# A change to a kernel

A Trainium2 kernel in raw Bass. Each change is traced through the code before it is run; then its result is given, and at the end why.

## The inputs

From the reference program:

~~~python
D_MODEL = 1024
BATCH = 1
SEQ = 512
DEPTH = 1
CHUNK = 64
Q_BLOCK = 128
TOKEN_BLOCK = 128
EPS = 1e-6
SB_HEADS = 8
SB_HEAD_DIM = 64
SB_WIDTH = SB_HEADS * SB_HEAD_DIM
MLA_HEADS = 8
MLA_NOPE_DIM = 64
MLA_ROPE_DIM = 32
MLA_QK_DIM = MLA_NOPE_DIM + MLA_ROPE_DIM
MLA_V_DIM = 64
MLA_Q_RANK = 384
MLA_KV_RANK = 256
MLA_WIDTH = MLA_HEADS * MLA_V_DIM
ROPE_THETA = 10000.0
MIX_WIDTH = SB_WIDTH + MLA_WIDTH
IN_SPLITS = (SB_WIDTH, 2 * SB_WIDTH, 3 * SB_WIDTH,
             3 * SB_WIDTH + MLA_Q_RANK,
             3 * SB_WIDTH + MLA_Q_RANK + MLA_KV_RANK)
IN_PROJ_WIDTH = 3 * SB_WIDTH + MLA_Q_RANK + MLA_KV_RANK + MLA_ROPE_DIM
PEER_HEADS = 8
PEER_N_KEYS = 128
PEER_N_EXPERTS = PEER_N_KEYS * PEER_N_KEYS
PEER_KEY_DIM = 256
PEER_HALF_DIM = PEER_KEY_DIM // 2
PEER_TOPK = 16
HEAD_DIM = 64
N_HEADS = D_MODEL // HEAD_DIM
ML_HEADS = N_HEADS // 4
FOX_HEADS = (N_HEADS - ML_HEADS) // 2
MOBA_HEADS = N_HEADS - ML_HEADS - FOX_HEADS
FOX_W = FOX_HEADS * HEAD_DIM
def setup_inputs(seed=0):
    out = dict(first_inputs(seed))
    for name, value in second_inputs(seed + 1).items():
        if name != "x":
            out[name + "_2"] = value
    return out
def setup_inputs(seed=0):
    import zlib
    import numpy as np
    out = dict(_drawn_inputs(seed))
    spreads = {}
    factors = {'attn_norm': 2.718,
     'cq_norm': 5.819,
     'ckv_norm': 3.772,
     'q_norm': 5.11,
     'k_norm': 5.144,
     'sb_out_norm': 5.322,
     'mla_out_norm': 5.332,
     'ffn_norm': 8.0,
     'peer_w_q': 5.248,
     'peer_sub_keys': 5.24,
     'peer_u': 5.77,
     'peer_v': 5.215,
     'b_ada_2': 7.261,
     'norm1_g_2': 8.0,
     'norm2_g_2': 22.819,
     'fox_f_bias_2': 25.389,
     'fox_q_g_2': 23.049,
     'fox_k_g_2': 25.532,
     'ml_conv_b_2': 64.0,
     'ml_i_bias_2': 64.0,
     'ml_f_bias_2': 43.493,
     'ml_h_g_2': 64.0,
     'moba_q_g_2': 24.601,
     'moba_k_g_2': 22.799,
     'ml_conv_w_2': 6.075}
    for name, (base, spread) in spreads.items():
        noise = np.random.default_rng([zlib.crc32(name.encode()), seed]).standard_normal(out[name].shape)
        drawn = base * np.exp(spread * noise) if base else spread * noise
        out[name] = __import__('jax').numpy.asarray(drawn.astype(out[name].dtype))
    for name, factor in factors.items():
        out[name] = (out[name] * factor).astype(out[name].dtype)
    return out
~~~

## The kernel

This version passes the check below. Parts that the changes do not touch are left out, as marked.

~~~python
from contextlib import ExitStack
import math
import numpy as np
import concourse.bass as bass
import concourse.mybir as mybir
F32 = mybir.dt.float32
F32R = mybir.dt.float32r
BF16 = mybir.dt.bfloat16
I32 = mybir.dt.int32
U32 = mybir.dt.uint32
ALU = mybir.AluOpType
ACT = mybir.ActivationFunctionType
AX = mybir.AxisListType.X
ds = bass.ds
P = 128
T = 512
TB = T // P
D = 1024
KD = D // P
EPS = 1e-6
MASKED = -1e30
SB_H, HD = 8, 64
SB_W = SB_H * HD
MLA_H, NOPE, ROPE, MLA_QK, MLA_V = 8, 64, 32, 96, 64
Q_RANK, KV_RANK = 384, 256
IN1 = 3 * SB_W + Q_RANK + KV_RANK + ROPE
CQ0, CKV0, KPE0 = 3 * SB_W, 3 * SB_W + Q_RANK, 3 * SB_W + Q_RANK + KV_RANK
CHUNK = 64
PH, PK, PN, PD = 8, 16, 128, 128
# ... lines 30 to 43 left out
def program(nc, a, out):
    with ExitStack() as ctx:
# ... lines 46 to 52 left out
        psum = [ctx.enter_context(nc.psum_tensor(f"bank{i}", [P, 512], F32)) for i in range(2)]
# ... lines 54 to 58 left out
        hT, hT_r = sb_twin("hT", [P, KD, T])
        ident = sb("ident", [P, P])
# ... lines 61 to 69 left out
        cos = sb("cos", [P, TB, ROPE // 2])
        sin = sb("sin", [P, TB, ROPE // 2])
        GQ, GK = 2, 2 + SM_H
# ... lines 73 to 76 left out
        stat = sb("stat", [P, 2, TB])
        rstd = sb("rstd", [P, 2, TB])
# ... lines 79 to 81 left out
        def view(start, *dims, of=None):
            n = math.prod(dims)
            assert start + n <= ARENA, (start, dims)
            ap = arena[:, start:start + n] if of is None else of[:, :]
            if len(dims) == 2:
                ap = ap.rearrange("p (a b) -> p a b", b=dims[1])
            if len(dims) == 3:
                ap = ap.rearrange("p (a b c) -> p a b c", b=dims[1], c=dims[2])
            return ap
# ... lines 91 to 102 left out
        def col(name, k):
            return vec[:, place[name][0] + k:place[name][0] + k + 1]
        def split(dve, value, high, low):
            nc.vector.tensor_copy(high, value)
            dve.drain()
            return nc.vector.tensor_tensor(low, value, high.bitcast(F32), ALU.subtract)
# ... lines 109 to 125 left out
        def norm_T(tag, src, segments, dst, dstT, gain_cols=None, shift_cols=None, gain_row=None,
# ... lines 127 to 133 left out
            with nc.Block() as block:
# ... lines 135 to 143 left out
                def _(act):
                    act.preload_act_table_set("natural_log_exp_and_others")
                    for tb in tbs[:nt // 2]:
                        if ready:
                            ready(act, tb)
                        for s, (c0, w) in enumerate(segments):
                            nc.scalar.activation((dst if scratch is None else scratch)[:, tb, c0:c0 + w],
                                                 src[:, tb, c0:c0 + w], ACT.Square,
                                                 accum_out=stat[:, s, tb:tb + 1]).then_inc(squared, 1)
# ... lines 153 to 155 left out
                    nc.scalar.activation(rstd[:, 0:ns, t], stat[:, 0:ns, t], ACT.Exp,
                                         scale=-0.5).then_inc(rstd_ready, 1)
# ... lines 158 to 168 left out
                def _(dve):
                    for tb in tbs[nt // 2:]:
                        if ready:
                            ready(dve, tb)
                        for s, (c0, w) in enumerate(segments):
                            i = src[:, tb, c0:c0 + w]
                            nc.vector.scalar_tensor_tensor(out=(dst if scratch is None else scratch)[:, tb, c0:c0 + w],
                                                           in0=i, scalar=1.0, in1=i, op0=ALU.mult, op1=ALU.mult,
                                                           accum_out=stat[:, s, tb:tb + 1])
# ... lines 178 to 213 left out
        def attention(tag, kind, heads, K, scratch, stage, q_gain, k_gain, v, dst, mask, kbias=None,
# ... lines 215 to 236 left out
            with nc.Block() as block:
# ... lines 238 to 346 left out
                def _(act):
# ... lines 348 to 350 left out
                    def prepare(h):
                        if stage:
                            act.wait_ge(q_turned, h + 1)
                            act.wait_ge(scores, TB * h)
                            if q_gain is None:
                                nc.scalar.activation(qT[0:K, :], q_ps[0:K, :], ACT.Copy,
                                                     scale=float(HD) ** -0.5).then_inc(q_ready, 1)
                            else:
                                nc.scalar.activation(qT[0:K, :], q_ps[0:K, :], ACT.Copy,
                                                     scale=q_gain(h)).then_inc(q_ready, 1)
                        else:
                            act.wait_ge(scores, TB * h)
                            nc.scalar.activation(qT[0:K, :], qk_T(h)[0], ACT.Copy,
                                                 scale=float(HD) ** -0.5).then_inc(q_ready, 1)
                    def block_of(h, tb):
                        n, b = width(tb), tb % AHEAD
                        s = s_ps[b][:, 0:n]
                        if kind == "softmax":
                            act.wait_ge(ready_for_exp, TB * h + tb + 1)
                            act.wait_ge(turned, TB * h + tb + 1)
                            nc.scalar.activation(probs[:, b, 0:n], s, ACT.Exp, bias=peak[:, tb:tb + 1],
                                                 accum_out=total[:, tb:tb + 1]).then_inc(probs_ready, 1)
                        elif kind == "mlstm":
                            act.wait_ge(scores, TB * h + tb + 1)
                            act.wait_ge(probs_ready, TB * h + tb + 1)
                            nc.scalar.activation(work[:, b, 0:n], decay_ps[b][:, 0:n], ACT.Exp,
                                                 bias=decay[1](tb, h)).then_inc(half, 1)
                        else:
# ... lines 379 to 382 left out
                            nc.scalar.activation(work[:, b, 0:n], work[:, b, 0:n], ACT.Exp, scale=-1.0)
                            act.drain()
                            nc.scalar.activation(work[:, b, 0:n], work[:, b, 0:n], ACT.Ln,
                                                 bias=1.0).then_inc(half, 1)
                    def finish(h, tb):
# ... lines 388 to 390 left out
                        nc.scalar.activation(probs[:, tb % 2, 0:n], work[:, AHEAD + tb, 0:n],
                                             ACT.Exp).then_inc(probs_ready, 1)
# ... lines 393 to 425 left out
                def _(dve):
# ... lines 427 to 448 left out
                    def first(h, tb):
# ... lines 450 to 455 left out
                        elif kind == "mlstm":
                            dve.wait_ge(half, TB * h + tb + 1)
                            dve.wait_ge(turned, TB * h + tb + 1)
                            nc.vector.scalar_tensor_tensor(out=probs[:, b, 0:n], in0=s, scalar=1.0, in1=work[:, b, 0:n],
                                                           op0=ALU.mult, op1=ALU.mult,
                                                           accum_out=total[:, tb:tb + 1]).then_inc(probs_ready, 1)
                        else:
# ... lines 463 to 470 left out
                            nc.vector.tensor_tensor(work[:, AHEAD + b, 0:n], s, work[:, AHEAD + b, 0:n],
                                                    ALU.subtract).then_inc(ready_for_exp, 1)
# ... lines 473 to 477 left out
                    def third(h, tb):
                        dve.wait_ge(summed, TB * h + tb + 3)
                        o = o_ps[tb % 2][:, 0:HD]
                        if kind == "stick":
                            nc.vector.tensor_copy(dst(tb, h), o).then_inc(stored, 1)
# ... lines 483 to 491 left out
                        nc.vector.tensor_scalar(dst(tb, h), o, recip[:, tb:tb + 1], None, ALU.mult).then_inc(stored, 1)
                    def head(h, last):
                        if deep:
# ... lines 495 to 498 left out
                            for tb in range(1, TB):
                                second(h, tb)
                                if not last:
                                    first(h + 1, tb - 1)
                                third(h, tb)
                            if not last:
                                first(h + 1, 3)
                            return
                        second(h, 0)
                        first(h, 2)
# ... lines 509 to 512 left out
                        first(h, 3)
                        third(h, 1)
                        second(h, 2)
                        if not last:
                            first(h + 1, 0)
                        second(h, 3)
                        third(h, 2)
                        if not last:
                            first(h + 1, 1)
# ... lines 522 to 524 left out
                    for tb in range(AHEAD):
                        first(0, tb)
                    with dve.Fori(0, heads - 1) as h:
                        head(h, False)
                    head(heads - 1, True)
        R = 6
        GT = 2 * P
        U_RING, V_RING, DIAG, Q_T, SC = 0, R * D, 2 * R * D, 2 * R * D + R * P, 2 * R * D + R * P + 2 * GT
        W_Q = SC + 2 * PH * 2 * PN
        KEYS_T = W_Q + KD * 2 * PD
        TK = KEYS_T + 2 * PH * PN
        PROJ_SB = TK + 1740
        Q_UP = PROJ_SB + TB * 3 * SB_W
        K_FULL = Q_UP + TB * MLA_H * MLA_QK
# ... lines 539 to 545 stand in the diff
        proj_sb, proj_lat = view(PROJ_SB, TB, 3 * SB_W), view(SC, TB, LAT_W)
        w_uq, w_ukv = view(W_Q, Q_RANK // P, MLA_H * MLA_QK), view(W_Q + 2304, KV_RANK // P, MLA_H * (NOPE + MLA_V))
        assert W_Q + 2304 + 2048 <= PROJ_SB
        pe_gain_q, pe_gain_k = view(37900, ROPE), view(37932, ROPE)
        ffn_gain = sb("ffn_gain", [P, D])
        ang = view(TK + 1280, 6, TB * ROPE // 2)
        assert TK + 1280 + 6 * TB * ROPE // 2 <= PROJ_SB
        pos_i = sb("pos_i", [TB, P], I32)
        pos_rows = sb("pos_rows", [TB, P])
        pos_f = sb("pos_f", [P, TB])
        inv_freq = sb("inv_freq", [P, ROPE // 2])
        bias_row, bias_cols = sb("bias_row", [1, 2, 16]), sb("bias_cols", [P, 2])
# ... lines 558 to 561 left out
        w_in_all = a["w_in"][0].rearrange("(k p) n -> p k n", p=P)
        def load_w_in(sync, i):
            c0, n = in_tiles[i]
            sync.dma_start(w_in[i], w_in_all[:, :, c0:c0 + n]).then_inc(w_in_loaded[i % 2], 16)
        vec_loaded, vec_zeroed = sem("vec_loaded"), sem("vec_zeroed")
        pos_loaded, pos_float, pos_turned, gain_loaded = sem("pos_loaded"), sem("pos_float"), sem("pos_turned"), sem("gain_loaded")
        const_ready, vec_turned, vec_ready = sem("const_ready"), sem("vec_turned"), sem("vec_ready")
        angles = sem("angles")
# ... lines 570 to 575 left out
        ADA_TILE = 512
        ADA_TILES = 6 * D // ADA_TILE
# ... lines 578 to 580 left out
        assert DIAG + 1024 <= SC and TK + 1280 <= PROJ_SB
        ADA_EARLY = 8
        ada_w = [view((Q_UP if t < ADA_EARLY else ADA0) + t % 2 * KD * ADA_TILE, KD, ADA_TILE) for t in range(ADA_TILES)]
        assert ADA0 + 2 * KD * ADA_TILE <= DIAG and Q_UP + 2 * KD * ADA_TILE <= 37900
# ... lines 585 to 588 left out
        def load_ada(sync, t):
            if t % ADA_EARLY >= 2:
                sync.wait_ge(ada_used, t - 1)
            sync.dma_start(ada_w[t], w_ada[:, :, t * ADA_TILE:(t + 1) * ADA_TILE]).then_inc(ada_loaded[t % 2], 16)
# ... lines 593 to 601 left out
                                                     op0=ALU.mult, op1=ALU.add)
            ins.then_inc(ada_used, 1)
        def ada_turn(pe, t):
            pe.wait_ge(ada_used, t + 1)
            for c in range(CHUNKS):
                n = t * CHUNKS + c
                ins = nc.tensor.matmul(ada_ps[:, n:n + 1], ada_sum[t % 4][:, c * P:(c + 1) * P], ones[:, 0:1],
                                       start=True, stop=True)
            ins.then_inc(ada_turned, 1)
        in_summed, in_copied, w_in_split = sem("in_summed"), sem("in_copied"), sem("w_in_split")
        n1_squared, n1_mean, n1_rstd, n1_normed, n1_turned, n1_copied = norm_sems
        w_first_loaded, h_split, silu_ready = attention_sems[0:3]
# ... lines 614 to 619 stand in the diff
            nc.vector.tensor_tensor(whole[0], pos_f[:, :].unsqueeze(2).to_broadcast([P, TB, n]),
                                    inv_freq[:, :].unsqueeze(1).to_broadcast([P, TB, n]), ALU.mult)
            for i, (quarter, shift) in enumerate(((0.0, 0.0), (0.25, math.pi / 2))):
                t, r = ang[:, 1 + i, :], ang[:, 3 + i, :]
                dve.drain()
                nc.vector.tensor_scalar(t, ang[:, 0, :], 1 / TWO_PI, quarter, ALU.mult, ALU.add)
                dve.drain()
                nc.vector.tensor_scalar(t, t, TO_INT, TO_INT, ALU.add, ALU.subtract)
                dve.drain()
                nc.vector.scalar_tensor_tensor(out=r, in0=t, scalar=-TURN[0], in1=ang[:, 0, :], op0=ALU.mult,
                                               op1=ALU.add)
                for part in TURN[1:]:
                    dve.drain()
                    nc.vector.scalar_tensor_tensor(out=r, in0=t, scalar=-part, in1=r, op0=ALU.mult, op1=ALU.add)
                dve.drain()
                nc.vector.tensor_scalar(r, r, shift, 3.1415925, ALU.add, ALU.min)
                dve.drain()
                nc.vector.tensor_scalar(r, r, -3.1415925, None, ALU.max).then_inc(angles, 1)
        def small_gain_cols(dve):
            nc.vector.tensor_scalar(gains[0:NOPE, 0:1], small[0:NOPE, 0:1], MLA_QK ** -0.5, None, ALU.mult)
            nc.vector.memset(gains[NOPE:MLA_QK, 0:1], MLA_QK ** -0.5)
            nc.vector.tensor_copy(gains[0:NOPE, 1:2], small[0:NOPE, 1:2])
            nc.vector.memset(gains[NOPE:MLA_QK, 1:2], 1.0)
            for c0, n, g, scale in ((GQ, FOX_H, 2, HD ** -0.5), (GQ + FOX_H, MOBA_H, 4, HD ** -0.5),
                                    (GK, FOX_H, 3, 1.0), (GK + FOX_H, MOBA_H, 5, 1.0)):
                nc.vector.tensor_scalar(gains[0:HD, c0:c0 + n], small[0:HD, g:g + 1].to_broadcast([HD, n]),
                                        scale, None, ALU.mult)
        with nc.Block() as block:
            @block.sync
            def _(sync):
# ... lines 650 to 652 left out
                c0, n = in_tiles[0]
                sync.dma_start(w_in[0][:, 0:KH, :], w_in_all[:, 0:KH, c0:c0 + n]).then_inc(w_first_loaded, 16)
# ... lines 655 to 663 left out
                for i, (name, n) in enumerate(small_gains):
                    sync.dma_start(small_rows[i:i + 1, 0:n], a[name]).then_inc(vec_loaded, 16)
                c0, n = in_tiles[0]
                sync.dma_start(w_in[0][:, KH:KD, :], w_in_all[:, KH:KD, c0:c0 + n]).then_inc(w_in_loaded[0], 16)
                load_w_in(sync, 1)
                for t in range(2):
                    load_ada(sync, t)
# ... lines 671 to 673 left out
                for i in range(2, 6):
                    sync.wait_ge(in_summed, TB * (i - 1))
                    load_w_in(sync, i)
                    for t in ADA_AT[i]:
                        load_ada(sync, t)
# ... lines 679 to 682 left out
            def _(pool):
                nc.gpsimd.memset(vec_rows[:, :], 0.0).then_inc(vec_zeroed, 1)
                nc.gpsimd.memset(small_rows[:, :], 0.0).then_inc(vec_zeroed, 1)
                nc.gpsimd.memset(ident[:, :], 0.0)
# ... lines 687 to 693 left out
                for m in (ident, ident_bf):
# ... lines 695 to 708 left out
                pool.drain().then_inc(const_ready, 1)
            @block.tensor
            def _(pe):
                pe.wait_ge(const_ready, 1)
                for i in range(2):
                    nc.tensor.transpose(psum[7][0:SM_H, BIAS_AT + i:BIAS_AT + i + 1], bias_row[0:1, i, 0:SM_H], ident[0:1, 0:1])
                pe.wait_ge(pos_float, 1)
                nc.tensor.transpose(psum[7][:, POS_AT:POS_AT + TB], pos_rows[:, :], ident[0:TB, 0:TB])
                pe.wait_ge(vec_loaded, 16 * (len(pieces) + len(small_gains)))
                nc.tensor.transpose(psum[7][:, VEC_AT:VEC_AT + P], vec_rows[:, :], ident[:, :])
                nc.tensor.transpose(psum[7][:, SMALL_AT:SMALL_AT + 8], small_rows[:, :], ident[0:8, 0:8]).then_inc(vec_turned, 1)
                pe.wait_ge(n1_normed, TB)
                for k in range(KD):
                    if k >= 4:
                        pe.wait_ge(n1_copied, k - 3)
                    for tb in range(TB):
                        ins = nc.tensor.transpose(psum[k % 4][:, tb * P:(tb + 1) * P], rows[:, tb, k * P:(k + 1) * P],
                                                  ident[:, :])
                    ins.then_inc(n1_turned, 1)
                pe.wait_ge(n1_copied, KH + 1)
                for i, (_, n) in enumerate(in_tiles):
                    parts = w_in_hi[i % 2][n], w_in_lo[i % 2][n]
                    pe.wait_ge(w_in_split, i + 2 if i else 1)
                    for tb in range(TB):
                        m = TB * i + tb
                        if m >= 7:
                            pe.wait_ge(in_copied, m - 6)
                        for k in range(KD):
                            if m == 0:
                                pe.wait_ge(h_split, k + 1)
                                if k == KH:
                                    pe.wait_ge(w_in_split, 2)
# ... lines 741 to 748 stand in the diff
                for tb in (1, 3):
                    act.wait_ge(x_loaded[tb], 16)
                    nc.scalar.activation(rows[:, tb, :], x[:, tb, :], ACT.Square,
                                         accum_out=stat[:, 0, tb:tb + 1]).then_inc(n1_squared, 1)
                act.wait_ge(n1_mean, 1)
                nc.scalar.activation(stat[:, 0, :], stat[:, 0, :], ACT.Ln)
                act.drain()
                nc.scalar.activation(rstd[:, 0, :], stat[:, 0, :], ACT.Exp, scale=-0.5).then_inc(n1_rstd, 1)
                act.wait_ge(vec_ready, 1)
                for k in range(KD):
                    act.wait_ge(n1_turned, k + 1)
# ... lines 760 to 776 stand in the diff
                    dve.wait_ge(x_loaded[tb], 16)
                    nc.vector.scalar_tensor_tensor(out=rows[:, tb, :], in0=x[:, tb, :], scalar=1.0, in1=x[:, tb, :],
                                                   op0=ALU.mult, op1=ALU.mult, accum_out=stat[:, 0, tb:tb + 1])
                dve.wait_ge(pos_loaded, 16)
                nc.vector.tensor_copy(pos_rows[:, :], pos_i[:, :]).then_inc(pos_float, 1)
                dve.drain()
                dve.wait_ge(n1_squared, 2)
                nc.vector.tensor_scalar(stat[:, 0, :], stat[:, 0, :], 1.0 / D, EPS, ALU.mult, ALU.add).then_inc(n1_mean, 1)
                dve.wait_ge(n1_rstd, 1)
                for tb in range(TB):
                    nc.vector.tensor_scalar(rows[:, tb, :], x[:, tb, :], rstd[:, 0, tb:tb + 1], None,
                                            ALU.mult).then_inc(n1_normed, 1)
                dve.wait_ge(vec_turned, 1)
                nc.vector.tensor_copy(vec[:, :], psum[7][:, VEC_AT:VEC_AT + P]).then_inc(vec_ready, 1)
                nc.vector.tensor_copy(bias_cols[0:SM_H, :], psum[7][0:SM_H, BIAS_AT:BIAS_AT + 2])
                nc.vector.tensor_copy(small[:, :], psum[7][:, SMALL_AT:SMALL_AT + 8])
# ... lines 793 to 806 stand in the diff
                        if i >= 2:
                            dve.wait_ge(in_summed, TB * (i - 1))
# ... lines 809 to 820 stand in the diff
        rows_flat = rows[:, :, :].rearrange("p b d -> p (b d)")
        squares_q = rows_flat[:, 0:3072].rearrange("p (n d) -> p n d", d=MLA_QK)
        q_pe = rows_flat[:, 3072:4096].rearrange("p (n d) -> p n d", d=ROPE)
        squares_k = hT_flat[:, 0:2048].rearrange("p (n d) -> p n d", d=NOPE)
        t_pe = rows_flat[:, 2048:3072].rearrange("p (i n) -> p i n", i=4)
        k_pe, u_pe, pe_rot = view(0, TB, ROPE), view(128, 4, TB * ROPE // 2), view(384, TB, ROPE)
        ss_q, ss_k, ss_pe = view(512, TB * MLA_H), view(544, TB * MLA_H), view(576, TB)
        pe_junk = view(580, TB, ROPE)
        rms_q, rms_k = view(708, TB * MLA_H), view(740, TB * MLA_H)
# ... lines 830 to 847 stand in the diff
                ada_weigh(dve, t)
        def up_pe(pe):
            pe.wait_ge(up_loaded, 32)
            for i, (w, n) in enumerate(up_tiles):
                k0, kt = (0, KQ) if i < 2 else (KQ, KKV)
                for tb in range(TB):
                    m = TB * i + tb
                    if m >= 6:
                        pe.wait_ge(up_copied, m - 5)
                    for k in range(kt):
                        ins = nc.tensor.matmul(psum[m % 6][:, 0:n], hT[:, k0 + k, tb * P:(tb + 1) * P],
                                               w[:, k, :], start=(k == 0), stop=(k == kt - 1))
                    ins.then_inc(up_summed, 1)
            for t in range(ADA_EARLY, ADA_TILES):
                ada_turn(pe, t)
        def up_act(act):
            for i, (_, n) in enumerate(up_tiles):
                for tb in range(TB):
                    m = TB * i + tb
                    act.wait_ge(up_summed, m + 1)
                    if i < 2:
                        nc.scalar.copy(q_up[:, tb, i * 384:(i + 1) * 384], psum[m % 6][:, 0:n]).then_inc(up_copied, 1)
                        continue
                    if m == 2 * TB:
                        act.drain()
                        nc.scalar.activation(squares_q, q_heads, ACT.Square).then_inc(squared, 1)
# ... lines 874 to 877 left out
                    nc.scalar.copy(k_of[:, h0:h0 + 4, 0:NOPE], heads[:, :, 0:NOPE])
                    nc.scalar.copy(v_of[:, h0:h0 + 4, :], heads[:, :, NOPE:]).then_inc(up_copied, 1)
        squared, rms_mean, rms_ready = sem("squared"), sem("rms_mean"), sem("rms_ready")
        keys_turned = sem("keys_turned")
        heads_scaled, keys_roped, keys_copied = angles, in_copied, w_in_split
# ... lines 883 to 886 left out
        def turn_keys(pe, g):
            pe.wait_ge(keys_loaded, 16)
            after(pe, keys_copied, g)
            for i in range(4):
                ins = nc.tensor.transpose(psum[6][:, i * PN:(i + 1) * PN], key_rows[:, 4 * g + i, :], ident[:, :])
            ins.then_inc(keys_turned, 1)
        def copy_keys(act, g):
            act.wait_ge(keys_turned, g + 1)
            nc.scalar.copy(keysT[:, 4 * g:4 * g + 4, :].rearrange("p a b -> p (a b)"), psum[6][:, :]).then_inc(keys_copied, 1)
        def square_k(act):
            nc.scalar.activation(squares_k, k_heads[:, :, 0:NOPE], ACT.Square)
            for tb in range(TB):
                ins = nc.scalar.activation(pe_junk[:, tb, :], proj_lat[:, tb, KPE:KPE + ROPE], ACT.Square,
                                           accum_out=ss_pe[:, tb:tb + 1])
            ins.then_inc(squared, 1)
        def root_heads(act, i):
            ss, rms = ((ss_q, rms_q), (ss_k, rms_k))[i]
            act.wait_ge(rms_mean, i + 1)
            nc.scalar.activation(ss, ss, ACT.Ln)
            act.drain()
            nc.scalar.activation(rms, ss, ACT.Exp, scale=-0.5).then_inc(rms_ready, 1)
        def sum_q(dve):
# ... lines 909 to 911 left out
            nc.vector.tensor_scalar(ss_q, ss_q, 1.0 / MLA_QK, EPS, ALU.mult, ALU.add).then_inc(rms_mean, 1)
        def sum_k(dve):
# ... lines 914 to 919 left out
            nc.vector.tensor_scalar(ss_k, ss_k, 1.0 / MLA_QK, EPS, ALU.mult, ALU.add).then_inc(rms_mean, 1)
        def turn_q_places(dve, g):
# ... lines 922 to 927 left out
            c = cos[:, b, :].unsqueeze(2).to_broadcast([P, 2, MLA_H, HALF])
            s = sin[:, b, :].unsqueeze(2).to_broadcast([P, 2, MLA_H, HALF])
# ... lines 930 to 932 left out
        def add_q_places(dve, g):
# ... lines 934 to 936 left out
            nc.vector.tensor_tensor(q[:, :, NOPE:NOPE + HALF], flat[0], flat[1], ALU.subtract)
# ... lines 938 to 948 left out
        def rope_k(pool):
            nc.gpsimd.tensor_tensor(k_pe, proj_lat[:, :, KPE:KPE + ROPE],
# ... lines 951 to 954 left out
            for o, u, w in zip(t, (x1, x2, x1, x2), (cos, sin, sin, cos)):
                nc.gpsimd.tensor_tensor(o, u, w[:, :, :], ALU.mult)
            pool.drain()
            nc.gpsimd.tensor_tensor(pe_rot[:, :, 0:HALF], t[0], t[1], ALU.subtract)
# ... lines 959 to 972 left out
        opening_sems = [vec_zeroed, const_ready, pos_float, pos_turned, vec_turned, vec_ready]
# ... lines 974 to 1002 left out
        def turn_q(p, pe, head):
            kind, h, _, _, _ = head_bufs(p, head)
            K = MLA_QK if kind else HD
# ... lines 1006 to 1015 left out
        def turn_k(p, pe, head):
            kind, h, _, _, _ = head_bufs(p, head)
            K = MLA_QK if kind else HD
# ... lines 1019 to 1028 left out
        def copy_q(p, act, head):
            kind, h, n, qT, _ = head_bufs(p, head)
            K = MLA_QK if kind else HD
# ... lines 1032 to 1034 left out
            nc.scalar.activation(qT[0:K, :], p.q_ps[0:K, 0:GT], ACT.Copy,
                                 scale=gains[0:K, 0:1] if kind else float(HD) ** -0.5).then_inc(q_ready, 1)
        def copy_k(p, engine, copy, head):
            kind, h, n, _, kT = head_bufs(p, head)
            K = MLA_QK if kind else HD
# ... lines 1040 to 1045 left out
            else:
                copy(kT[0:K, :], p.k_ps[0:K, 0:p.n_max]).then_inc(k_ready, 1)
# ... lines 1048 to 1058 left out
        def log_one_plus(p, act, u):
# ... lines 1060 to 1069 left out
            nc.scalar.activation(o, o, ACT.Ln, bias=1.0).then_inc(logged, 1)
        def before_exp(p, dve, u):
# ... lines 1072 to 1086 left out
            nc.vector.tensor_tensor(p.work1[:, 0:n], s, p.work1[:, 0:n], ALU.subtract).then_inc(ready_for_exp, 1)
        def exponents(p, act, u):
# ... lines 1089 to 1091 left out
            if kind:
                after(act, stored, u - 1)
                nc.scalar.activation(p.probs[:, 0:n], p.s_ps[u % len(p.s_ps)][:, 0:n], ACT.Exp, bias=peak[:, u % 2:u % 2 + 1],
                                     accum_out=total[:, u % 2:u % 2 + 1]).then_inc(probs_ready, 1)
            else:
                nc.scalar.activation(p.probs[:, 0:n], p.work1[:, 0:n], ACT.Exp).then_inc(probs_ready, 1)
# ... lines 1098 to 1106 left out
        def copy_probs(p, engine, copy, u):
# ... lines 1108 to 1110 left out
            copy(p.probsT[:, 0:n], p.t_ps[:, 0:n]).then_inc(turned_out, 1)
# ... lines 1112 to 1121 left out
        def store_out(p, engine, copy, u):
# ... lines 1123 to 1130 left out
            else:
                copy(rows[:, tb, h * HD:(h + 1) * HD], p.o_ps).then_inc(stored, 1)
# ... lines 1133 to 1201 left out
        def query_at(Q, late=False):
# ... lines 1203 to 1213 left out
        def out_projection(tag, w, w_parts, order, loaded, gate_row=None):
            split_w, summed = sem(tag + "split"), sem(tag + "summed")
            with nc.Block() as block:
# ... lines 1217 to 1228 left out
                def _(dve):
                    dve.wait_ge(loaded, 16)
                    for k in range(KD):
# ... lines 1232 to 1234 left out
                        split(dve, w[:, order[k], :], *[part[:, order[k], :] for part in w_parts]).then_inc(split_w, 1)
# ... lines 1236 to 1241 left out
        def o1_step(pe, g, banks, tb, k, w, at=None):
# ... lines 1243 to 1254 left out
        def add_bias(dve):
            dve.wait_ge(ada_turned, ADA_TILES)
            c0, n = place["b_ada_2"]
            nc.vector.tensor_tensor(mod[:, :], ada_ps[:, 0:n], vec[:, c0:c0 + n], ALU.add)
            dve.drain()
            for i, (norm, scale0) in enumerate((("norm1_g_2", SC1), ("norm2_g_2", SC2))):
                c0, n = place[norm]
# ... lines 1262 to 1307 left out
        LAST = (STEPS - 1) * PK
# ... lines 1309 to 1353 left out
        def copy_query(act, n):
# ... lines 1355 to 1357 left out
            nc.scalar.copy(q_T[:, :, t], qs_ps[:, :].rearrange("p (c t) -> p c t", t=GT)[:, :, t]).then_inc(q_copied, 1)
# ... lines 1359 to 1388 left out
        late = hT_flat[:, 2048:4096]
# ... lines 1390 to 1392 left out
        def n5_act(act, tb):
            nc.scalar.activation(stat[:, 0, tb:tb + 1], stat[:, 0, tb:tb + 1], ACT.Ln)
            act.drain()
            nc.scalar.activation(rstd[:, 0, tb:tb + 1], stat[:, 0, tb:tb + 1], ACT.Exp, scale=-0.5).then_inc(b_rstd, 1)
        def n5_mean(dve, tb):
            nc.vector.tensor_scalar(stat[:, 0, tb:tb + 1], stat[:, 0, tb:tb + 1], 1.0 / D, EPS, ALU.mult, ALU.add).then_inc(b_mean, 1)
        def n5_scale(dve, tb):
            nc.vector.tensor_scalar(rows[:, tb, :], x[:, tb, :], rstd[:, 0, tb:tb + 1], None, ALU.mult).then_inc(b_normed, 1)
# ... lines 1401 to 1447 left out
        def load_w_2(sync, t):
# ... lines 1449 to 1454 left out
            c0, n = TILES_2[t]
            sync.dma_start(loaded_2(t), w_in_2[:, :, c0:c0 + n + GATES_WITH.get(t, 0)]).then_inc(w_2_loaded[t % 2], 16)
# ... lines 1457 to 1477 left out
        def rms_square(act, g, i):
            act.drain()
            after(act, r2_summed, 2 * g + i)
            nc.scalar.activation(squares_of[g].rearrange("p n d -> p (n d)"), proj2_of[g][:, i, 0:SM_QK],
                                 ACT.Square).then_inc(r2_squared, 1)
# ... lines 1483 to 1490 left out
        def rms_exp(act, g):
# ... lines 1492 to 1495 left out
            nc.scalar.activation(both, both, ACT.Exp, scale=-0.5).then_inc(r2_ready, 1)
# ... lines 1497 to 1505 left out
        def gates_log(act, g):
# ... lines 1507 to 1512 left out
            nc.scalar.activation(t[0:NG, :], t[0:NG, :], ACT.Ln, bias=1.0).then_inc(g2_log, 1)
# ... lines 1514 to 1532 left out
        def gates_floor(act, g):
            o = gate_of[g].floor[MF:MF + ML_H, g * GT:(g + 1) * GT]
            act.wait_ge(g2_done, g + 1)
            nc.scalar.activation(o, o, ACT.Exp, scale=-1.0).then_inc(g2_floor, 1)
# ... lines 1537 to 1573 left out
        def gate_square(act, g):
            act.wait_ge(stored, (3 + g) * UNITS)
            nc.scalar.activation(ml_sq_of[g].rearrange("p (b h) d -> p b (h d)", b=2), rows[:, 2 * g:2 * g + 2, SM_W:],
                                 ACT.Square).then_inc(y2_squared, 1)
        def gate_reduce(dve, g):
# ... lines 1579 to 1581 left out
            nc.vector.tensor_scalar(ml_ss, ml_ss, 1.0 / HD, EPS, ALU.mult, ALU.add).then_inc(y2_mean, 1)
        def gate_rms(act, g):
# ... lines 1584 to 1586 left out
            nc.scalar.activation(ml_ss, ml_ss, ACT.Exp, scale=-0.5).then_inc(y2_rms, 1)
# ... lines 1588 to 1608 left out
        def o2_copy(act, g, k):
            act.wait_ge(y2_turned, KD * g + k + 1)
            nc.scalar.copy(hT_of[g][:, k, :], psum[4 + k % 4][:, 0:GT]).then_inc(y2_copied, 1)
# ... lines 1612 to 1658 left out
        def copy_q2(p, act, h):
            act.wait_ge(k_turned if p.o_beside_s else q_turned, p.H0 + h + 1)
            act.wait_ge(scored, p.U0 + 2 * (h - len(p.qT)) + 2 if h >= len(p.qT) else p.U0)
            nc.scalar.activation(p.qT[h % len(p.qT)][0:HD, :], p.q_ps[0:HD, 0:GT], ACT.Copy,
                                 scale=gains[0:HD, GQ + h:GQ + h + 1]).then_inc(q_ready, 1)
# ... lines 1664 to 1716 left out
        def before_exp2(p, dve, u):
# ... lines 1718 to 1726 left out
            nc.vector.scalar_tensor_tensor(out=p.probs[u % 2][:, 0:n], in0=s, scalar=HD ** -0.5, in1=p.work0[:, 0:n],
                                           op0=ALU.mult, op1=ALU.mult,
                                           accum_out=total2[:, u % 4:u % 4 + 1]).then_inc(ready_for_exp, 1)
        def exponents2(p, act, u):
            h, tb, n, ml = unit2(p, u)
            if not ml:
# ... lines 1733 to 1735 left out
                nc.scalar.activation(p.probs[u % 2][:, 0:n], p.s_ps[u % 2][:, 0:n], ACT.Exp, bias=peak[:, u % 2:u % 2 + 1],
                                     accum_out=total2[:, u % 4:u % 4 + 1]).then_inc(probs_ready, 1)
# ... lines 1738 to 1747 left out
        def copy_probs2(p, engine, copy, u):
# ... lines 1749 to 1751 left out
            copy(p.probsT[:, 0:n], p.t_ps[:, 0:n]).then_inc(turned_out, 1)
# ... lines 1753 to 1860 left out
        def block2_act(act, slot):
            if slot in (0, 1):
                act.wait_ge(y_added, slot + 1)
                nc.scalar.activation(rows[:, slot, :], x[:, slot, :], ACT.Square,
                                     accum_out=stat[:, 0, slot:slot + 1]).then_inc(b_squared, 1)
            if slot == 3:
# ... lines 1867 to 1869 left out
                nc.scalar.activation(rstd[:, 0, 0:2], stat[:, 0, 0:2], ACT.Exp, scale=-0.5).then_inc(b_rstd, 1)
# ... lines 1871 to 1882 left out
            if 0 <= t < 8 and k == 4:
                act.wait_ge(in2_part, t + 1)
                nc.scalar.copy(proj2_dst(0, t)[:, 0, :], in2_bank(t, 0)[:, 0:TILES_2[t][1]]).then_inc(in2_half, 1)
            t -= 1
            if 0 <= t < 10 and k == 0:
                act.wait_ge(in2_summed, t + 1)
                if t < 8:
                    nc.scalar.copy(proj2_dst(0, t)[:, 1, :], in2_bank(t, 1)[:, 0:TILES_2[t][1]]).then_inc(in2_copied, 1)
# ... lines 1891 to 1929 left out
        def block2_dve(dve, slot):
            if slot == 2:
                dve.wait_ge(b_squared, 8)
                nc.vector.tensor_scalar(stat[:, 0, 0:2], stat[:, 0, 0:2], 1.0 / D, EPS, ALU.mult, ALU.add).then_inc(b_mean, 1)
            if slot in (4, 5):
                b = slot - 4
                dve.wait_ge(b_rstd, 3)
                nc.vector.tensor_scalar(rows[:, b, :], x[:, b, :], rstd[:, 0, b:b + 1], None, ALU.mult).then_inc(b_normed, 1)
# ... lines 1938 to 1990 left out
        def load_b(sync, i):
# ... lines 1992 to 1996 left out
            c0, n = TILES_2[t]
            sync.dma_start(raw_b(i).rearrange("p (k n) -> p k n", n=n), w_in_2[:, :, c0:c0 + n]).then_inc(w_2_loaded[i % 2], 16)
# ... lines 1999 to 2001 left out
        def share_exp(act, s):
            act.wait_ge(best_ready, s + 1)
            nc.scalar.activation(best_exp, best, ACT.Exp, bias=best_neg, accum_out=best_sum).then_inc(exp_done, 1)
# ... lines 2005 to 2054 left out
        def opening_act(act):
            act.wait_ge(stored, UNITS)
            for s, c in enumerate(HALVES):
                nc.scalar.activation(n3_junk[:, 1, c], rows[:, 1, c], ACT.Square,
                                     accum_out=stat[:, s, 1:2]).then_inc(open_squared, 1)
# ... lines 2060 to 2062 left out
            nc.scalar.activation(rstd[:, :, 0:2], stat[:, :, 0:2], ACT.Exp, scale=-0.5).then_inc(open_rstd, 1)
            for k in range(KD):
                act.wait_ge(open_turned, k + 1)
                nc.scalar.activation(hT_of[0][:, k, :], psum[4 + k % 3][:, 0:GT], ACT.Copy,
                                     scale=col("sb_out_norm", k)).then_inc(open_copied, 1)
            def root(tb):
# ... lines 2069 to 2071 left out
                nc.scalar.activation(rstd[:, 0, tb:tb + 1], stat[:, 0, tb:tb + 1], ACT.Exp, scale=-0.5).then_inc(open_rstd, 1)
# ... lines 2073 to 2081 left out
            nc.scalar.activation(rows[:, 1, :], x[:, 1, :], ACT.Square, accum_out=stat[:, 0, 1:2]).then_inc(open_squared, 1)
# ... lines 2083 to 2086 left out
        def opening_dve(dve, choose):
# ... lines 2088 to 2105 left out
            def scale(tb):
# ... lines 2107 to 2123 left out
        with nc.Block() as block:
            @block.sync
            def _(sync):
                up_sync(sync)
                sync.wait_ge(ada_used, ADA_TILES)
# ... lines 2129 to 2275 left out
            def _(act):
# ... lines 2277 to 2282 left out
                def spread(s, j):
# ... lines 2284 to 2288 left out
                    nc.scalar.activation(diag[:, m % R, :], ident[:, :], ACT.Copy,
                                         scale=coef[:, s % 2, j:j + 1]).then_inc(diag_ready, 1)
                def in_background(slot):
# ... lines 2292 to 2303 left out
                    if slot in (BE, BE + 1):
                        tb = 2 + slot - BE
                        act.wait_ge(stored, 2 * UNITS)
                        for s, c0 in enumerate((0, SB_W)):
                            nc.scalar.activation(att_b.work0[:, 0:512], rows[:, tb, c0:c0 + 512], ACT.Square,
                                                 accum_out=stat[:, s, tb:tb + 1]).then_inc(b_squared, 1)
                            act.drain()
                    if slot == BE + 2:
# ... lines 2312 to 2314 left out
                        nc.scalar.activation(rstd[:, :, 2:4], stat[:, :, 2:4], ACT.Exp, scale=-0.5).then_inc(b_rstd, 1)
                    if BE + 5 <= slot < BE + 5 + KD:
                        k = slot - BE - 5
                        act.wait_ge(b_turned, k + 1)
                        nc.scalar.activation(hT_of[1][:, k, :], psum[4 + k % 4][:, 0:GT], ACT.Copy,
                                             scale=col("sb_out_norm", k)).then_inc(b_copied, 1)
                    if slot in (N4_0, N4_0 + 1):
                        tb = 2 + slot - N4_0
                        act.wait_ge(o1_added, tb + 1)
                        nc.scalar.activation(rows[:, tb, :], x[:, tb, :], ACT.Square,
                                             accum_out=stat[:, 0, tb:tb + 1]).then_inc(b_squared, 1)
                    if slot == N4_0 + 2:
# ... lines 2327 to 2329 left out
                        nc.scalar.activation(rstd[:, 0, 2:4], stat[:, 0, 2:4], ACT.Exp, scale=-0.5).then_inc(b_rstd, 1)
                    if N4_0 + 5 <= slot < N4_0 + 5 + KD // 2:
                        for k in range(2 * (slot - N4_0 - 5), 2 * (slot - N4_0 - 5) + 2):
                            act.wait_ge(b_turned, KD + k + 1)
                            nc.scalar.copy(hT_of[1][:, k, :], psum[4 + k % 4][:, 0:GT]).then_inc(b_copied, 1)
# ... lines 2335 to 2338 left out
                for i in range(STEPS + 1):
                    for j in range(PK):
# ... lines 2341 to 2356 left out
                        if i * PK + j == N5_0:
                            act.wait_ge(y_added, 3)
                            nc.scalar.activation(rows[:, 2, :], x[:, 2, :], ACT.Square, accum_out=stat[:, 0, 2:3]).then_inc(b_squared, 1)
# ... lines 2360 to 2363 left out
            def _(dve):
# ... lines 2365 to 2414 left out
                def dot(s, j):
# ... lines 2416 to 2419 left out
                    nc.vector.scalar_tensor_tensor(out=u_ring[:, n % R, :], in0=u_ring[:, n % R, :], scalar=1.0,
                                                   in1=h_ps[:, :], op0=ALU.mult, op1=ALU.mult,
                                                   accum_out=pre[:, s % 2, j:j + 1]).then_inc(u_used, 1)
# ... lines 2423 to 2530 left out
        with nc.Block() as block:
# ... lines 2532 to 2612 left out
            def _(dve):
# ... lines 2614 to 2622 left out
                nc.vector.scalar_tensor_tensor(out=rows[:, 3, :], in0=x[:, 3, :], scalar=1.0, in1=x[:, 3, :], op0=ALU.mult, op1=ALU.mult,
                                               accum_out=stat[:, 0, 3:4])
# ... lines 2625 to 2735 left out
        def n6_stat(act, tb):
            nc.scalar.activation(n6_junk[tb] if tb < 2 else rows[:, tb, :], x[:, tb, :], ACT.Square,
                                 accum_out=stat[:, 0, tb:tb + 1]).then_inc(n6_squared, 1)
# ... lines 2739 to 2796 left out
        FIRST, LAST = range(2), range(2 + LOOP * DN_SLOTS, KF)
# ... lines 2798 to 2806 left out
        with nc.Block() as block:
# ... lines 2808 to 2827 left out
            def _(pe):
# ... lines 2829 to 2854 left out
                def tile(f, slot, turn):
                    first, last = f is FIRST[0], f is LAST[-1]
# ... lines 2857 to 2900 left out
            def _(dve):
                dve.sem_inc(act_ready, 2)
                nc.vector.scalar_tensor_tensor(out=rows[:, 3, :], in0=x[:, 3, :], scalar=1.0, in1=x[:, 3, :], op0=ALU.mult, op1=ALU.mult,
                                               accum_out=stat[:, 0, 3:4])
# ... lines 2905 to 2964 left out
~~~

## The check

Each version is built for the chip and then run in the instruction-level simulator with its race detector on. The run must end, and the outputs must be finite and agree with the reference within bounds. A version can fail by a data race, a semaphore race, a deadlock, NaN or inf, wrong values, a read of memory that it has not written, or a refusal by the build. The simulator fills memory that was never written with NaN and refuses most reads of bytes that still belong to an earlier tile.

## Change 1, to the kernel above

~~~diff
--- before.py
+++ after.py
@@ -539,7 +539,7 @@
         V_ALL = K_FULL + TB * MLA_H * MLA_QK
         assert V_ALL + TB * MLA_H * MLA_V <= 37900
         LAT_W = Q_RANK + KV_RANK + ROPE
-        in_tiles = [(i * 384, 384) for i in range(4)] + [(3 * SB_W + i * 336, 336) for i in range(2)]
+        in_tiles = [(3 * SB_W + i * 336, 336) for i in range(2)] + [(i * 384, 384) for i in range(4)]
         w_in = [view(i % 2 * KD * 384, KD, n) for i, (_, n) in enumerate(in_tiles)]
         w_in_hi = [{n: view_r((2 + i) * KD * 384, KD, n) for n in (384, 336)} for i in range(2)]
         w_in_lo = [{n: view_r(i * KD * 384, KD, n) for n in (384, 336)} for i in range(2)]
@@ -614,6 +614,49 @@
         ADA_AT = {1: (0, 1), 2: (2, 3), 3: (4,), 4: (5,), 5: (6, 7)}
         KH = KD // 2
         VEC_AT, SMALL_AT, BIAS_AT, POS_AT = P, 2 * P, 2 * P + 8, 2 * P + 16
+        LATENTS = [(0, Q_RANK), (Q_RANK, KV_RANK)]
+        lat_junk = [view(SC + TB * LAT_W + i * Q_RANK, Q_RANK) for i in range(2)]
+        assert TB * LAT_W + 2 * Q_RANK <= 2 * PH * 2 * PN
+        LAT_K = (Q_RANK + KV_RANK) // P
+        LAT_BANKS = (3, 4, 5, 6, 3)
+        def latent_squares(act):
+            act.drain()
+            for tb in range(TB):
+                for g, (c0, w) in enumerate(LATENTS):
+                    nc.scalar.activation(lat_junk[g][:, 0:w], proj_lat[:, tb, c0:c0 + w], ACT.Square,
+                                         accum_out=stat[:, g, tb:tb + 1]).then_inc(n1_squared, 1)
+                act.drain()
+        def latent_means(dve):
+            dve.wait_ge(n1_squared, 2 + 2 * TB)
+            for g, (_, w) in enumerate(LATENTS):
+                nc.vector.tensor_scalar(stat[:, g, :], stat[:, g, :], 1.0 / w, EPS, ALU.mult, ALU.add).then_inc(n1_mean, 1)
+        def latent_roots(act):
+            act.wait_ge(n1_mean, 3)
+            nc.scalar.activation(stat[:, :, :], stat[:, :, :], ACT.Ln)
+            act.drain()
+            nc.scalar.activation(rstd[:, :, :], stat[:, :, :], ACT.Exp, scale=-0.5).then_inc(n1_rstd, 1)
+        def latent_scale(dve):
+            dve.wait_ge(n1_rstd, 2)
+            for tb in range(TB):
+                for g, (c0, w) in enumerate(LATENTS):
+                    o = proj_lat[:, tb, c0:c0 + w]
+                    nc.vector.tensor_scalar(o, o, rstd[:, g, tb:tb + 1], None, ALU.mult).then_inc(n1_normed, 1)
+        def latent_turn(pe):
+            pe.wait_ge(n1_normed, TB + 2 * TB)
+            for k in range(LAT_K):
+                if k < 4:
+                    pe.wait_ge(in_copied, TB * len(in_tiles) - 6 + k)
+                else:
+                    pe.wait_ge(n1_copied, KD + 2)
+                for tb in range(TB):
+                    ins = nc.tensor.transpose(psum[LAT_BANKS[k]][:, tb * P:(tb + 1) * P], proj_lat[:, tb, k * P:(k + 1) * P],
+                                              ident[:, :])
+                ins.then_inc(n1_turned, 1)
+        def latent_copy(act):
+            for k in range(LAT_K):
+                act.wait_ge(n1_turned, KD + k + 1)
+                nc.scalar.activation(hT[:, k, :], psum[LAT_BANKS[k]][:, :], ACT.Copy,
+                                     scale=col("cq_norm", k)).then_inc(n1_copied, 1)
         def turn_angles(dve):
             n = ROPE // 2
             whole = [ang[:, i, :].rearrange("p (b j) -> p b j", j=n) for i in range(6)]
@@ -741,8 +784,12 @@
                             ins = product(psum[m % 7][:, 0:n], h_rows(k, tb), [part[:, k, :] for part in parts],
                                           k == 0, k == KD - 1)
                         ins.then_inc(in_summed, 1)
-                    for t in ADA_AT.get(i, ()):
-                        ada_turn(pe, t)
+                    if i < len(in_tiles) - 1:
+                        for t in ADA_AT.get(i, ()):
+                            ada_turn(pe, t)
+                latent_turn(pe)
+                for t in ADA_AT[len(in_tiles) - 1]:
+                    ada_turn(pe, t)
             @block.scalar
             def _(act):
                 act.preload_act_table_set("natural_log_exp_and_others")
@@ -760,17 +807,23 @@
                     nc.scalar.activation(hT[:, k, :], psum[k % 4][:, :], ACT.Copy,
                                          scale=col("attn_norm", k)).then_inc(n1_copied, 1)
                 act.wait_ge(w_in_loaded[0], 16)
-                nc.scalar.copy(w_in_hi[0][384][:, KH:KD, :], w_in[0][:, KH:KD, :]).then_inc(n1_copied, 1)
+                nc.scalar.copy(w_in_hi[0][in_tiles[0][1]][:, KH:KD, :], w_in[0][:, KH:KD, :]).then_inc(n1_copied, 1)
                 c0, n = place["c_2"]
                 nc.scalar.activation(silu_c[:, :], vec[:, c0:c0 + n], ACT.Silu).then_inc(silu_ready, 1)
                 for i, (c0, n) in enumerate(in_tiles):
                     for tb in range(TB):
                         act.wait_ge(in_summed, TB * i + tb + 1)
-                        dst = proj_sb[:, tb, c0:c0 + n] if i < 4 else proj_lat[:, tb, c0 - CQ0:c0 - CQ0 + n]
+                        dst = proj_sb[:, tb, c0:c0 + n] if c0 < CQ0 else proj_lat[:, tb, c0 - CQ0:c0 - CQ0 + n]
                         nc.scalar.copy(dst, psum[(TB * i + tb) % 7][:, 0:n]).then_inc(in_copied, 1)
-                act.wait_ge(angles, 2)
-                nc.scalar.activation(sin[:, :, :].rearrange("p b j -> p (b j)"), ang[:, 3, :], ACT.Sin)
-                nc.scalar.activation(cos[:, :, :].rearrange("p b j -> p (b j)"), ang[:, 4, :], ACT.Sin)
+                    if i == 1:
+                        latent_squares(act)
+                    if i == 3:
+                        act.wait_ge(angles, 2)
+                        nc.scalar.activation(sin[:, :, :].rearrange("p b j -> p (b j)"), ang[:, 3, :], ACT.Sin)
+                        nc.scalar.activation(cos[:, :, :].rearrange("p b j -> p (b j)"), ang[:, 4, :], ACT.Sin)
+                        act.preload_act_table_set("natural_log_exp_and_others")
+                        latent_roots(act)
+                latent_copy(act)
             @block.vector
             def _(dve):
                 for tb in (0, 2):
@@ -793,14 +846,14 @@
                 nc.vector.tensor_copy(pos_f[:, :], psum[7][:, POS_AT:POS_AT + TB])
                 dve.wait_ge(w_first_loaded, 16)
                 first = slice(0, KH)
-                split(dve, w_in[0][:, first, :], w_in_hi[0][384][:, first, :], w_in_lo[0][384][:, first, :]).then_inc(w_in_split, 1)
+                split(dve, w_in[0][:, first, :], w_in_hi[0][in_tiles[0][1]][:, first, :], w_in_lo[0][in_tiles[0][1]][:, first, :]).then_inc(w_in_split, 1)
                 for k in range(KD):
                     dve.wait_ge(n1_copied, k + 1)
                     split_h(dve, k).then_inc(h_split, 1)
                 dve.wait_ge(n1_copied, KD + 1)
                 late = slice(KH, KD)
-                nc.vector.tensor_tensor(w_in_lo[0][384][:, late, :], w_in[0][:, late, :],
-                                        w_in_hi[0][384][:, late, :].bitcast(F32), ALU.subtract).then_inc(w_in_split, 1)
+                nc.vector.tensor_tensor(w_in_lo[0][in_tiles[0][1]][:, late, :], w_in[0][:, late, :],
+                                        w_in_hi[0][in_tiles[0][1]][:, late, :].bitcast(F32), ALU.subtract).then_inc(w_in_split, 1)
                 for i, (_, n) in enumerate(in_tiles):
                     if i:
                         dve.wait_ge(w_in_loaded[i % 2], 16 * (i // 2) + 16)
@@ -809,12 +862,16 @@
                         split(dve, w_in[i], w_in_hi[i % 2][n], w_in_lo[i % 2][n]).then_inc(w_in_split, 1)
                     if i == 1:
                         dve.wait_ge(silu_ready, 1)
+                    if i == 3:
+                        latent_means(dve)
+                    if i == 5:
+                        latent_scale(dve)
                     for t in ADA_AT.get(i, ()):
                         ada_weigh(dve, t)
-                dve.wait_ge(const_ready, 1)
-                turn_angles(dve)
-                small_gain_cols(dve)
-        latent = view(0, TB, LAT_W)
+                    if i == 3:
+                        dve.wait_ge(const_ready, 1)
+                        turn_angles(dve)
+                        small_gain_cols(dve)
         q_up, k_full = view(Q_UP, TB, MLA_H * MLA_QK), view(K_FULL, TB, MLA_H * MLA_QK)
         v_all = view(V_ALL, TB, MLA_H * MLA_V)
         hT_flat = hT[:, :, :].rearrange("p k t -> p (k t)")
@@ -830,18 +887,13 @@
         key_rows, keysT = view(1024, 2 * PH, PD), view(KEYS_T, 2 * PH, PN)
         KQ, KKV = Q_RANK // P, KV_RANK // P
         KPE = Q_RANK + KV_RANK
-        def load_late_ada(sync):
-            for t in range(ADA_EARLY, ADA_EARLY + 2):
-                load_ada(sync, t)
-        norm_T("n2_", proj_lat, [(0, Q_RANK), (Q_RANK, KV_RANK)], latent, hT, gain_cols=lambda k: col("cq_norm", k),
-               loads=load_late_ada)
         up_summed, up_copied = sem("up_summed"), sem("up_copied")
         keys_loaded = sem("keys_loaded")
         up_tiles = [(w_uq[:, :, i * 384:(i + 1) * 384], 384) for i in range(2)]
         up_tiles += [(w_ukv[:, :, i * 512:(i + 1) * 512], 512) for i in range(2)]
         def up_sync(sync):
             sync.dma_start(key_rows, a["peer_sub_keys"][0].rearrange("c h n d -> n (c h) d")).then_inc(keys_loaded, 16)
-            for t in range(ADA_EARLY + 2, ADA_TILES):
+            for t in range(ADA_EARLY, ADA_TILES):
                 load_ada(sync, t)
         def up_dve(dve):
             for t in range(ADA_EARLY, ADA_TILES):
~~~

### Trace

1. Inventory.
- `in_tiles`: the two 336-wide latent tiles become 0 and 1, and the four 384-wide ones become 2 to 5. This touches `w_in`, `w_in_hi` and `w_in_lo`.
- New helpers: `latent_squares`, `latent_means`, `latent_roots`, `latent_scale`, `latent_turn`, `latent_copy`. They touch `lat_junk`, `stat`, `rstd`, `proj_lat`, `hT`, banks 3 to 6 and the `n1_*` semaphores.
- PE: `latent_turn` goes after the tile loop, and the turns of ada tiles 6 and 7 follow it.
- ACT: squares after i=1; sines, table preload and roots after i=3; copies at the end. The `dst` test becomes `c0 < CQ0`.
- DVE: means at i=3, scale at i=5, and `turn_angles` and `small_gain_cols` move to the end of i=3.
- The `norm_T("n2_")` block and `latent` are removed. Ada loads 8 and 9 move into `up_sync`.

2. Tile geometry. `w_in[i]` starts at (i%2)*3072 with 2688 elements for i=0,1 and 3072 after. Could a stale view be picked? The loop picks `w_in_hi[i % 2][n]`, and the three hard-coded `[384]` keys for tile 0 are now `in_tiles[0][1]` = 336. Tile 2 (384) replaces tile 0 (336) in the same slot. Its load waits `in_summed` >= 4, and so does the DVE split (TB*(2-1)), so tile 0's matmuls are finished. The last tile, 5, waits for 16, which ends tile 3. Load counts `16 * (i // 2) + 16` depend on the index only.

3. Destination. c0=1536 gives `proj_lat` columns 0..335, c0=1872 gives 336..671, and tile 2 has c0=0 and goes to `proj_sb`. Banks remain (TB*i+tb)%7, the same numbering on both engines.

4. Space for `lat_junk`. SC = 12288+768+512 = 13568. `proj_lat` ends at 13568+2688 = 16256, and the two junk rows end at 17024. W_Q is 17664. Among the views with printed addresses, `ang` starts at 23040 and `w_uq` at 17664, and the `DIAG + 1024 <= SC` assert bounds a neighbour below. The home of the low half of h and of some scratch is in left-out lines; no printed line puts anything in 16256..17024 during this block.

5. Squares. ACT writes `proj_lat` with tiles 0 and 1, then `act.drain()`, then Square reads. Is the junk row a WAW across tb? g uses separate rows, and a drain closes each tb. `n1_squared`: 2 from the first norm, plus 8, gives 10 = 2 + 2*TB. The old wait for 2 cannot be met by the new increments, because ACT reaches them only after `n1_mean` >= 1.

6. Overwriting `stat[:,0,:]`: its last reader was ACT's Exp into `rstd`, with drains since. The DVE means wait for 10 and increment `n1_mean` to 2 and 3. ACT waits for 3, takes Ln in place, drains, and Exp fills all of `rstd`. Is there a WAR on `rstd[:,0,:]` with the first norm's DVE scaling? Those four operations raised `n1_normed` to 4, PE waited for `n1_normed` TB, and ACT waited on PE's `n1_turned` before copying; closed. Widths: 1/384 for g=0 and 1/256 for g=1, as the reference norms need.

7. Scale. `n1_rstd` is 1 then 2, and `latent_scale` waits for 2. Eight increments take `n1_normed` from 4 to 12, and PE waits for TB + 2*TB = 12. Columns 640..671 (KPE) stay unscaled, which `square_k` and `rope_k` want. DVE writing in place while ACT squares? The squares ended before the means could begin.

8. PE turns against banks. The last products are m=17→3, 18→4, 19→5, 20→6, 21→0, 22→1, 23→2. `latent_turn` waits `in_copied` 24-6+k: k=0 needs 18 (m=17, bank 3), k=1 needs 19 (bank 4), k=2 needs 20 (bank 5), k=3 needs 21 (bank 6). Each is exactly the copy of the bank's last tenant. k=4 returns to bank 3 and waits `n1_copied` >= KD+2 = 10: 8 norm copies, 1 weight copy, 1 for latent copy k=0. Exact. The Trainium skill's PSUM page requires two engines to be kept off one bank and quadrant; ACT reading bank 3 while PE writes bank 4 respects that.

9. Copies out. ACT waits `n1_turned` 9..13, and PE raises it to 8+5 = 13. Does writing `hT` hit a reader? The products that read it precede the turns on PE; the Trainium skill's TensorE page says matmuls complete in program order, and ACT has also waited `in_summed` = 24. DVE's `split_h` reads ended before PE passed `h_split`. `col("cq_norm", k)` for k=3,4 runs on into the next gain, as the removed lambda's call did over the same five columns. `up_pe` then reads hT rows 0..2 and 3..4, which are the five written.

10. Cyclic waits, by engine.
- DVE i=3: means need ACT's squares, which need `in_summed` 8 only. Weigh 4 then needs its load, which waits `ada_used` 3.
- ACT i=3 waits `angles` 2. DVE gives it after weigh 4 and const_ready, and needs nothing from ACT past its squares.
- PE i=4 needs `w_in_split` 6, which DVE gives after `turn_angles`. PE's m=19 needs `in_copied` 13, and ACT has given 16 before stopping. m=23 needs 17, the first copy of tile 4, which follows the roots.
- ada_turn 4 on PE after i=3 waits `ada_used` 5, from DVE i=3.
- DVE i=5 splits first, then waits `n1_rstd` 2, from ACT at i=3. Weigh 6 and 7 follow; any wait for an older turn is met, since turns 0..5 are issued in PE's tiles 1 to 4.
- PE's turns 6 and 7 come last and nothing before them on ACT needs them.
No cycle.

11. Removed block. It supplied waits between `latent`, `hT` and the up block, and loaded ada 8 and 9. The first block's end now stands between them. `key_rows` occupies 1024..3072, old `w_in` bytes whose last user is a product of the first block. Ada 8 and 9 load without a wait into ADA0, also after that block; 10 and 11 wait `ada_used` 9 and 10. DVE weighs 8 to 11 in `up_dve`, so each has a load. The activation set: Sin is followed by the preload of the exp/ln set before Ln.

12. Semaphore totals. `angles` 2, `in_copied` 24 and `w_in_split` 7 are reused in the up block; the totals are as before (1+1+5 splits, 24 copies). `norm_sems` end at new values, and `norm_T` no longer handles them. Whether a later stage reuses them lies in left-out lines; nothing printed shows it.

13. Operands. PE transposes are fp32 128x128 into a 2 KiB bank; ACT reads PSUM and writes SBUF; DVE takes a [P,1] fp32 scalar. All are legal. `latent` has no other printed reader.

14. Weighing. No printed fault was found. The riskiest new access is the transpose into bank 3 at k=4, closed by `pe.wait_ge(n1_copied, KD + 2)`; next is bank reuse after the products, closed by `TB * len(in_tiles) - 6 + k`. The remaining doubt is unseen use of 16256..17024 and of `norm_sems`. The forecast is that this version passes.

Verdict before the run: it passes the check (chance of passing: 84 in 100).

### Result

The version passed the check. It also gave the right result on a Trainium2 chip.

## Why change 1 passed

A near version failed with a data race:

~~~text
PsumBankConflict: PSUM bank conflict (core 0): PE WRITE(bank6) and the earlier Activation READ(bank6) both use PSUM bank 6, partitions 0-31, and nothing orders them: the earlier instruction is Activation instruction #47 and engine PE is only synchronized with Activation instructions through #46.
Prior Instruction I-978 : ACT TensorCopy wait:S[in_summed]>=21 out=[dt.float32@arena_set+24652:[[38000, 128], [1, 384]]] in=[dt.float32@bank6_set:[[512, 128], [1, 384]]]  update:S[in_copied]++1
[cut]
~~~

From that version to this one:

~~~diff
--- before.py
+++ after.py
@@ -644,7 +644,8 @@
         def latent_turn(pe):
             pe.wait_ge(n1_normed, TB + 2 * TB)
-            pe.wait_ge(in_copied, TB * len(in_tiles) - 4)
             for k in range(LAT_K):
-                if k == 4:
+                if k < 4:
+                    pe.wait_ge(in_copied, TB * len(in_tiles) - 6 + k)
+                else:
                     pe.wait_ge(n1_copied, KD + 2)
                 for tb in range(TB):
~~~

The easiest place to break was the reuse of PSUM banks by `latent_turn`, which now follows the input products directly. ACT copies product m out of bank `(TB * i + tb) % 7`, so banks 3, 4, 5 and 6 last held products 17, 18, 19 and 20. Their copies bring `in_copied` to 18, 19, 20 and 21. The line `pe.wait_ge(in_copied, TB * len(in_tiles) - 6 + k)` waits for exactly 18 to 21 at k = 0 to 3. At k = 4 bank 3 comes round again, and `pe.wait_ge(n1_copied, KD + 2)` waits for 10: eight norm copies, the weight copy and the first latent copy.

The near version waited once, for `TB * len(in_tiles) - 4` = 20. That covers banks 3, 4 and 5 but not bank 6. Its message names the ACT copy that waits `S[in_summed]>=21`, which is product 20, reading bank 6. PE was ordered only through Activation instruction #46, and that read is #47.

The rule that two engines on one bank and quadrant must be ordered comes from the message. The Trainium skill's PSUM page states the same for hardware.

The trace in hindsight. The forecast was right. Step 8 decided it: it recounted each bank's last tenant and found 18, 19, 20 and 21, and the last of these is the count that the near version missed by one. Step 14 ranked the k = 4 return to bank 3 first and bank reuse after the products second; the run shows the second to be where a near version failed. Step 2 miscounts the hard-coded `[384]` keys: the diff replaces five of them, in three statements, and since all five become `in_tiles[0][1]` its conclusion holds. Steps 4, 12 and 14 left open an unseen use of 16256..17024 and of `norm_sems`. The pass settles for the simulator that neither breaks this version, and the chip run gave the right result as well.

To carry over. When a new PE stage reuses PSUM banks straight after another stage, work out each bank's last tenant and check that the wait before each write reaches the count of that tenant's copy-out; one shared wait must cover the latest of them.
